# A change to a kernel

A Trainium2 kernel in raw Bass. Each change is traced through the code before it is run; then its result is given, and at the end why.

## The inputs

From the reference program:

~~~python
D_MODEL = 2048
BATCH = 1
SEQ = 256
DEPTH = 1
GRID_W = 64
CTX_LEN = 256
EPS = 1e-6
CONV_DIM = D_MODEL // 2
CONV_WIDTH = 31
SGU_DIM = D_MODEL // 2
SGU_CHUNK = 128
SGU_GROUPS = SGU_DIM // 128
NA_HEAD_DIM = 64
NA_HEADS = (D_MODEL // 2) // NA_HEAD_DIM
NA_DIM = NA_HEADS * NA_HEAD_DIM
NA_KH = 8
NA_KW = 16
N_BRANCH = 3
D_FF = 4 * D_MODEL
Q_OFF = 2 * CONV_DIM + 2 * SGU_DIM
K_OFF = Q_OFF + NA_DIM
V_OFF = K_OFF + NA_DIM
G_OFF = V_OFF + NA_DIM
IN_DIM = G_OFF + N_BRANCH * D_MODEL
NEG_INF = -1e30
DEPTH_2 = 2
DSW_HEADS = 8
DSW_HEAD_DIM = D_MODEL // 16
DSW_WIDTH = DSW_HEADS * DSW_HEAD_DIM
DSW_PATTERNS = ((128, 1), (512, 4), (2048, 16))
DSW_BLOCK = 128
GLA_HEADS = 4
GLA_DK = D_MODEL // 16
GLA_DV = D_MODEL // 8
GLA_QK_WIDTH = GLA_HEADS * GLA_DK
GLA_WIDTH = GLA_HEADS * GLA_DV
GLA_RANK = 16
GLA_TAU = 16.0
S5_WIDTH = D_MODEL // 2
S5_GROUP = 16
S5_GROUPS = S5_WIDTH // S5_GROUP
S5_STATE = 64
S5_DT_MIN = 1e-3
S5_DT_MAX = 1e-1
HGRN_HEADS = 8
CHUNK = 64
def setup_inputs(seed=0):
    out = dict(first_inputs(seed))
    for name, value in second_inputs(seed + 1).items():
        if name != "x":
            out[name + "_2"] = value
    return out
def setup_inputs(seed=0):
    import zlib
    import numpy as np
    out = dict(_drawn_inputs(seed))
    spreads = {}
    factors = {'b_in': 5.337,
     'conv_b': 8.0,
     'conv_ln_g': 3.045,
     'conv_ln_b': 8.0,
     'sgu_ln_b': 8.0,
     'na_rpb': 3.451,
     'b_o': 4.946,
     'b_ff1': 3.814,
     'b_ff2': 4.899,
     's5_b_glu_2': 3.553,
     'sgu_ln_g': 3.409}
    for name, (base, spread) in spreads.items():
        noise = np.random.default_rng([zlib.crc32(name.encode()), seed]).standard_normal(out[name].shape)
        drawn = base * np.exp(spread * noise) if base else spread * noise
        out[name] = jnp.asarray(drawn.astype(out[name].dtype))
    for name, factor in factors.items():
        out[name] = (out[name] * factor).astype(out[name].dtype)
    return out
~~~

## The kernel

This version passes the check below. Parts that the changes do not touch are left out, as marked.

~~~python
from contextlib import ExitStack, contextmanager
import numpy as np
import concourse.bass as bass
import concourse.mybir as mybir
F32 = mybir.dt.float32
I32 = mybir.dt.int32
ACT = mybir.ActivationFunctionType
ALU = mybir.AluOpType
AX_X = mybir.AxisListType.X
ds = bass.ds
P = 128
D = 2048
KT = D // P
HW = D // 2
HT = HW // P
T = 256
FF = 4 * D
EPS = 1e-6
# ... lines 19 to 24 left out
DRS = 15
DCS = 31
PADW = 127
# ... lines 28 to 30 left out
A1, A2, SU, SV, WQ, WK, WV, WG = 0, 1024, 2048, 3072, 4096, 5120, 6144, 7168
PACKS = (
    (("b_in", 104), ("norm1_g", 16), ("conv_b", 8)),
    (("b_mod", 96), ("norm2_g", 16), ("b_o", 16)),
# ... lines 35 to 39 left out
COL = {}
for _n, _pack in enumerate(PACKS):
# ... lines 42 to 45 left out
STREAM = (
    ("mod", "w_mod", 0, 24, 16, 128),
    ("q", "w_in", WQ, 2, 16, 128), ("k", "w_in", WK, 2, 16, 128), ("v", "w_in", WV, 2, 16, 128),
# ... lines 49 to 51 left out
    ("gate_sgu", "w_in", WG + D, 4, 16, 128), ("out_sgu", "w_sgu_out", 0, 2, 8, 256),
    ("gate_att", "w_in", WG + 2 * D, 4, 16, 128), ("out_att", "w_na_out", 0, 2, 8, 256),
# ... lines 54 to 69 left out
    def __init__(self, sem, step=1):
        self.sem, self.step, self.n, self.round, self.per = sem, step, 0, None, 0
    def up(self):
        self.n += 1
        return self.step
    def now(self, more=0):
        n = (self.n + more) * self.step
        return n if self.round is None else self.round * (self.per * self.step) + n
    def next(self):
        self.n += 1
        return self.now()
# ... lines 81 to 86 left out
        yield i
    for c, k in per.items():
        assert c.n - start[c] == k, (c.sem, c.n - start[c], k)
        c.round, c.n = None, start[c] + n * k
def program(nc, dram, out):
    ctx = ExitStack()
    with ctx:
# ... lines 94 to 100 stand in the diff
        ones = sb("ones", [P, P])
        mirror = sb("mirror", [P, P])
        cvec = sb("cvec", [P, KT, 2])
        gain = sb("gain", [P, 3, KT])
        taps = sb("taps", [P, HT, 32])
        bq = sb("bq", [P, HT])
        small = sb("small", [P, 16])
        s5p = sb("s5p", [P, 12, 32])
        padrow = sb("padrow", [120, 2, PADW])
        psum = ctx.enter_context(nc.psum_tensor("psum", [P, 8, 512], F32))
        bias_rows = nc.dram_tensor("bias_rows", (NHEAD, DRS, PADW), F32).ap()
        def at(off, *shape):
            n = int(np.prod(shape))
            v = arena[:, off:off + n]
            if len(shape) == 2:
                return v.rearrange("p (a b) -> p a b", a=shape[0])
            if len(shape) == 3:
                return v.rearrange("p (a b c) -> p a b c", a=shape[0], b=shape[1])
            return v
        X = at(0, KT, T)
        H = at(4096, KT, 2 * T)
        H2 = at(4096, KT, T)
        FIN = at(4096, KT, T)
# ... lines 124 to 129 stand in the diff
        TAPN = at(20992, HW)
        SQ1 = at(12288, KT, T)
        NQ, NK = at(12288, HT, T), at(14336, HT, 2 * T)
        NV = at(18432, 4, HW)
        ATT = at(22528, HT, T)
        VROW = at(22528, HW)
        BIAS = at(24576, NHEAD, 6, GRID)
        ST_Q, ST_K = at(30720, T), at(30976, 2 * T)
        ST_V = at(31488, 4, P)
        ST_B = at(34048, 4, T)
        PR = [at(32000, 512), at(32512, 512)]
        PT = [at(33024, 512), at(33536, 512)]
        GATE = at(12288, KT, T)
# ... lines 143 to 145 left out
        MEAN = at(21488, T)
        ZU, ZV = at(24576, HT, T), at(26624, HT, T)
        VT = at(28672, 2, HW)
        WST = at(30720, HT, P)
# ... lines 150 to 152 left out
        RS = at(21232, T)
        WMASK = at(34048 - GRID, GRID)
        HID = at(12288, FF // P, T)
        RELU = at(34048, 4, T)
# ... lines 157 to 161 left out
        GATE2 = at(19456, KT, T)
        Y = at(23552, KT, T)
# ... lines 164 to 174 left out
        Y5P = at(8192, KT, T)
        QD, FD = at(22528, HT, T), at(24576, HT, T)
        ID = at(20480, 2, HW)
        GATE3 = at(34048, KT, T)
# ... lines 179 to 187 left out
        GLA = {"QL": at(4096, LEVELS + 1, 512), "KL": at(8704, LEVELS + 1, 512), "D": at(27648, 512),
               "F": at(28160, 512), "V": at(29696, 2, 512),
               "A": at(30720, LEVELS, P), "SC": at(31744, 2, 3, P), "SQ": at(4096, HT, T)}
        HG = {"QL": at(4096, LEVELS + 1, 512), "KL": at(8704, LEVELS + 1, 512), "D": at(28672, 512),
# ... lines 192 to 201 left out
        def sem(name):
            if name not in sems:
                sems[name] = ctx.enter_context(nc.semaphore(name))
            return sems[name]
# ... lines 206 to 210 left out
        def col(name, k=0, n=1):
            return cols[:, COL[name] + k:COL[name] + k + n]
        def over(ap, n, axis=1):
            a = ap.unsqueeze(axis)
            shape = [int(v) for v in a.shape]
            shape[axis] = n
            return a.broadcast_to(shape)
        def full(c, b):
            return f"bank{b}_full_for_{c}"
        def free(c, b):
            return f"bank{b}_read_by_{c}"
        @block.sync
        def _(sp):
# ... lines 224 to 226 left out
            for name, array, c0, turns, kt, width in STREAM:
                w = dram[array].rearrange("(k p) n -> p k n", p=P)
                def load(i, s, wait):
                    if wait:
                        sp.wait_ge(sem(f"slot{s}_used"), n[f"slot{s}_used"].next())
                    if name == "mod":
                        src = w[:, 4 * s:4 * s + 4, ds(i * 512, 512)]
                    elif kt == 64:
                        src = w[:, 16 * s:16 * s + 16, ds(i * width, width)]
                    else:
                        src = w[:, :, ds(i * 4 * width + (c0 + s * width), width)]
                    dst = ring[:, s, :].rearrange("p (k n) -> p k n", n=512 if name == "mod" else width)
                    sp.dma_start(dst, src).then_inc(sem(f"load_slot{s}"), 16)
# ... lines 240 to 254 left out
            sp.dma_start(out.rearrange("(t p) n -> p t n", p=P), at(12288, 2, D)).then_inc(sem("load_result"), 16)
            sp.wait_ge(sem("load_result"), 16)
        @block.tensor
        def _(pe):
# ... lines 259 to 265 left out
            def leave(ins, s):
                ins.then_inc(sem(f"slot{(s + 3) % 4}_used"), 1)
# ... lines 268 to 292 left out
            def token_major(name, x, toks, c, bias=None):
                def body(i, s):
                    w = slot(s, P)
                    take(s, c)
                    for t in range(toks):
                        o = psum[:, s, t * P:(t + 1) * P]
                        for k in range(KT):
                            mm = pe.matmul(o, x[:, k, t * P:(t + 1) * P], w[:, k, :], start=(k == 0),
                                           stop=(k == KT - 1 and bias is None))
# ... lines 302 to 307 left out
            def turn(pieces, b, c):
                take(b, c)
                for k, (piece, off) in enumerate(pieces):
# ... lines 311 to 313 left out
            def sum_rows(src, b, c, tiles):
                take(b, c)
                for k in range(tiles):
                    mm = pe.matmul(psum[:, b, 0:T], ones[:, :], src[:, k, :], start=(k == 0), stop=(k == tiles - 1))
                mm.then_inc(sem(full(c, b)), n[full(c, b)].up())
# ... lines 319 to 327 left out
            for q, (nat, what) in enumerate(((XN, "load_x"), (CN, "load_ctx"))):
                pe.wait_ge(sem(what), n[what].next())
                for k in range(0, KT, 2):
# ... lines 331 to 334 left out
            with rounds(pe, ROUNDS["mod"] // 2, per):
                for g in range(2):
                    take(g, "act")
                    for s in range(4):
                        w = slot(s, 512)
                        for k in range(4):
                            mm = pe.matmul(psum[0:2, g, :], cvec[:, 4 * s + k, :], w[:, k, :], start=(s == k == 0),
                                           stop=(s == k == 3))
# ... lines 343 to 356 stand in the diff
            units = [(h, b) for h in range(2) for b in range(2)]
            def attend(turns, nunits, scores, keys, values, dst_bank):
                per = {n["heads_staged"]: 1, n["probs_ready"]: nunits, n["probs_turned"]: nunits,
                       n[full("dve", dst_bank)]: 1}
                for b in range(2):
                    per[n[full("dve", 4 + b)]] = nunits // 2
                    per[n[full("act", 6 + b)]] = nunits // 2
# ... lines 364 to 390 left out
            def layer_norm(z, sq):
                pe.wait_ge(sem("ln_in"), n["ln_in"].next())
                sum_rows(z, 4, "dve", HT)
                pe.wait_ge(sem("squares_ready"), n["squares_ready"].next())
                sum_rows(sq, 5, "dve", HT)
            stationary("a2", H, "act")
            stationary("a1", H, "dve")
            stationary("su", H, "act")
            stationary("sv", H, "act")
# ... lines 400 to 418 left out
            stationary("gate_conv", H, "act")
# ... lines 420 to 422 left out
            stationary("gate_sgu", H, "act")
            pe.wait_ge(sem("sgu_ready"), n["sgu_ready"].next())
            stationary("out_sgu", ZU, "dve")
            stationary("gate_att", H, "act")
# ... lines 427 to 429 left out
            def rms(sq, tiles):
                pe.wait_ge(sem("squares_ready"), n["squares_ready"].next())
                sum_rows(sq, 4, "dve", tiles)
                pe.wait_ge(sem("normed"), n["normed"].next())
            rms(SUMSQ, 1)
# ... lines 435 to 448 left out
            rms(SUMSQ, 1)
            rms(SQ1, KT)
# ... lines 451 to 458 left out
            for k in range(KT):
                mm = pe.matmul(psum[0:16, 4, 0:T], GLW[:, 16 * k:16 * k + 16], H2[:, k, :], start=(k == 0),
                               stop=(k == KT - 1))
# ... lines 462 to 510 left out
            def head_norm(src, heads, each, sq):
                pe.wait_ge(sem("squares_ready"), n["squares_ready"].next())
# ... lines 513 to 525 left out
            rms(SUMSQ, 1)
# ... lines 527 to 572 left out
            pe.wait_ge(sem("squares_ready"), n["squares_ready"].next())
            sum_rows(SUMSQ, 4, "dve", 1)
            pe.wait_ge(sem("normed"), n["normed"].next())
            for t in range(2):
                for k in range(0, KT, 4):
                    turn([(FIN[:, k + m, t * P:(t + 1) * P], m * P) for m in range(4)], (k // 4) % 4, "act")
        @block.scalar
        def _(act):
            n = Counts()
            A = act.activation
            def settled(name):
                for b in range(4):
                    act.wait_ge(sem(free("act", b)), n[free("act", b)].now())
                act.sem_inc(sem(name), n[name].up())
            def begin():
                for b in range(8):
                    act.sem_inc(sem(free("act", b)), n[free("act", b)].up())
            def load(dst, src, name):
                act.dma_start(dst, src).then_inc(sem(name), 16)
# ... lines 592 to 607 left out
            for j in (3, 1, 0, 2, 4):
                r0 = 0
                for name, rows in PACKS[j]:
                    src = dram[name]
                    load(PACK[j][r0:r0 + rows, :], src.rearrange("(r p) -> r p", p=P), "load_packs")
# ... lines 613 to 616 left out
            load(VROW[0:1, :], dram["b_in"][WV:WV + HW].rearrange("(a n) -> a n", a=1), "load_vrow")
            for q in range(2):
                for k in range(0, KT, 2):
                    b = (k // 2) % 4
                    act.wait_ge(sem(full("act", b)), n[full("act", b)].next())
                    src = psum[:, b, :].rearrange("p (a t) -> p a t", a=2)
                    dst = (X, C)[q][:, k:k + 2, :]
                    ins = act.activation(dst, src, ACT.Copy)
                    ins.then_inc(sem(free("act", b)), n[free("act", b)].up())
            settled("x_turned")
            act.wait_ge(sem("packs_turned"), n["packs_turned"].next())
            for q, name in enumerate(("c", "c_ctx")):
                A(cvec[:, :, q], col(name, 0, KT), ACT.Silu).then_inc(sem("scalar_step"), n["scalar_step"].up())
                act.wait_ge(sem("scalar_step"), n["scalar_step"].now())
            act.sem_inc(sem("cvec_ready"), n["cvec_ready"].up())
            per = {n[f("act", b)]: 1 for b in range(2) for f in (full, free)}
            with rounds(act, ROUNDS["mod"] // 2, per) as i:
                for g in range(2):
                    act.wait_ge(sem(full("act", g)), n[full("act", g)].next())
                    A(MODROW[0:2, ds(i * 1024 + g * 512, 512)], psum[0:2, g, :], ACT.Copy).then_inc(
                        sem(free("act", g)), n[free("act", g)].up())
            settled("mod_rows")
            def root(what=RS):
# ... lines 640 to 646 stand in the diff
                                      psum[:, s, 0:toks * P].rearrange("p (t c) -> p t c", t=toks), ACT.Copy)
            def tiles(name, dst, func, bias=None, scale=1.0):
                def fn(i, s):
                    for m in range(WIDE[name]):
                        k = i * (4 * WIDE[name]) + (s * WIDE[name] + m)
                        kw = {} if bias is None else {"bias": bias[0][:, ds(i * (4 * WIDE[name]) + (
                            s * WIDE[name] + m + bias[1]), 1)]}
                        ins = A(one(dst, k), psum[:, s, m * T:(m + 1) * T], func, scale=scale, **kw)
                    return ins
                return fn
            emit("q", tiles("q", NQ, ACT.Identity, (bq, 0), 0.125))
            emit("k", lambda i, s: A(one(NK, i * 4 + s), psum[:, s, :], ACT.Identity,
                                     bias=cols[:, ds(i * 4 + (COL["b_in"] + WK // P + s), 1)]))
            emit("v", tokens(NV, 4))
            settled("qkv_ready")
            def softmax_rounds(turns, nunits, probs, turned, width):
# ... lines 663 to 666 left out
                with rounds(act, turns, per):
# ... lines 668 to 674 left out
                    for u in range(nunits):
# ... lines 676 to 682 left out
                        act.sem_inc(sem(free("act", b)), n[free("act", b)].up())
# ... lines 684 to 687 left out
            emit("a2", tiles("a2", CV, ACT.Sigmoid, (cols, COL["b_in"] + A2 // P)))
            settled("sig_ready")
            emit("su", tiles("su", ZU, ACT.Gelu_apprx_tanh, (cols, COL["b_in"] + SU // P)))
            emit("sv", tiles("sv", ZV, ACT.Gelu_apprx_tanh, (cols, COL["b_in"] + SV // P)))
            settled("uv_ready")
            for q in range(2):
                act.wait_ge(sem(full("act", 6 + q)), n[full("act", 6 + q)].next())
                ins = A(WST[:, 4 * q:4 * q + 4, :], psum[:, 6 + q, :].rearrange("p (g q) -> p g q", g=4), ACT.Copy)
                ins.then_inc(sem("sgu_turned"), n["sgu_turned"].up())
                act.wait_ge(sem("sgu_turned"), n["sgu_turned"].now())
                act.sem_inc(sem(free("act", 6 + q)), n[free("act", 6 + q)].up())
            root()
            for j in range(0, HT, 2):
                b = (j // 2) % 4
                act.wait_ge(sem(full("act", b)), n[full("act", b)].next())
                ins = A(VT[:, :, j * P:(j + 2) * P], psum[:, b, :].rearrange("p (t m) -> p t m", t=2), ACT.Copy)
                ins.then_inc(sem("sgu_turned"), n["sgu_turned"].up())
                act.wait_ge(sem("sgu_turned"), n["sgu_turned"].now())
                act.sem_inc(sem(free("act", b)), n[free("act", b)].up())
            def gate(name, k0):
                emit(name, tiles(name, GATE, ACT.Sigmoid, (cols, COL["b_in"] + (WG + k0) // P)))
                settled("gate_ready")
            gate("gate_conv", 0)
            root()
# ... lines 712 to 715 left out
            gate("gate_sgu", D)
            act.wait_ge(sem("gate_used"), n["gate_used"].next())
            gate("gate_att", 2 * D)
            root()
# ... lines 720 to 722 left out
            def ff1(i, s):
                act.wait_ge(sem("hidden_taken"), n["hidden_taken"].next())
                ins = A(RELU[:, s, :], psum[:, s, 0:T], ACT.Relu, bias=cols[:, ds(i * 4 + (COL["b_ff1"] + s), 1)])
                ins.then_inc(sem("hidden_raw"), n["hidden_raw"].up())
# ... lines 727 to 729 left out
            root()
            root()
# ... lines 732 to 739 left out
            act.sem_inc(sem(free("act", 4)), n[free("act", 4)].up())
# ... lines 741 to 749 left out
            root(GLA["SQ"][:, 0:4, :])
            root()
# ... lines 752 to 755 left out
            for q, name in enumerate(("s5_b_re_2", "s5_b_im_2")):
                load(S5BN[:, q, :, :], dram[name].rearrange("(j a) p h -> (a p) j h", a=2), "load_s5b")
            for q, name in enumerate(("s5_c_re_2", "s5_c_im_2")):
# ... lines 759 to 790 left out
            root(HG["SQ"])
            root()
            OUTB = at(12288, 2, D)
            act.wait_ge(sem("y_used"), n["y_used"].next())
            for t in range(2):
                for k in range(0, KT, 4):
# ... lines 797 to 802 left out
            act.sem_inc(sem("result_ready"), 1)
        @block.gpsimd
        def _(pool):
# ... lines 806 to 831 left out
            for h in range(NHEAD):
                for r in range(2):
                    src = bass.AP(bias_rows.tensor, h * DRS * PADW + (5 - r) * PADW,
                                  [[1, GRID], [PADW, 6], [1, GRID]])
                    pool.dma_start(BIAS[64 * r:64 * r + 64, h, :, :], src).then_inc(sem("load_bias"), 16)
# ... lines 837 to 865 left out
        def _(v):
            n = Counts()
            for b in range(8):
                v.sem_inc(sem(free("dve", b)), 1)
# ... lines 870 to 885 left out
                rows = sum(r for _, r in PACKS[j])
                v.tensor_copy(cols[:, j * P:j * P + rows], psum[:, j, 0:rows]).then_inc(
                    sem(free("dve", j)), n[free("dve", j)].up())
                v.wait_ge(sem(free("dve", j)), n[free("dve", j)].now())
            v.sem_inc(sem("packs_turned"), n["packs_turned"].up())
            v.wait_ge(sem(full("dve", 5)), n[full("dve", 5)].next())
# ... lines 892 to 926 stand in the diff
                    v.sem_inc(sem("squares_ready"), n["squares_ready"].up())
                else:
                    v.tensor_tensor(SQ1, src, src, ALU.mult).then_inc(
                        sem("squares_ready"), n["squares_ready"].up())
                    v.wait_ge(sem("squares_ready"), n["squares_ready"].now())
                finish_root(b, D)
                if shift is not None:
                    v.tensor_tensor(SQ1, src, over(RS, KT), ALU.mult).then_inc(
                        sem("vector_step"), n["vector_step"].up())
                    v.wait_ge(sem("vector_step"), n["vector_step"].now())
                for k in range(KT):
                    if shift is None:
                        ins = v.scalar_tensor_tensor(out=dst[:, k, :], in0=src[:, k, :], scalar=a(k), in1=RS,
                                                     op0=ALU.mult, op1=ALU.mult)
                    else:
                        ins = v.tensor_scalar(dst[:, k, :], SQ1[:, k, :], a(k), shift(k), ALU.mult, ALU.add)
# ... lines 943 to 951 stand in the diff
            bv = at(24576, NHEAD * 6, GRID)
            v.tensor_tensor(bv, bv, over(WMASK, NHEAD * 6), ALU.add).then_inc(
                sem("vector_step"), n["vector_step"].up())
            v.wait_ge(sem("vector_step"), n["vector_step"].now())
            v.wait_ge(sem("qkv_ready"), n["qkv_ready"].next())
            def softmax_rounds(turns, nunits, stage, add, weigh, probs, dst, dst_bank, steps, width):
                per = {n["vector_step"]: steps, n["scores_max"]: nunits, n["exp_done"]: nunits,
# ... lines 959 to 963 left out
                with rounds(v, turns, per) as i:
                    stage(i)
                    def top(u):
                        b = 4 + u % 2
                        v.wait_ge(sem(full("dve", b)), n[full("dve", b)].next())
                        add(i, u, b)
                        v.tensor_reduce(small[:, u % 2:u % 2 + 1], psum[:, b, 0:width], AX_X, ALU.max).then_inc(
                            sem("vector_step"), n["vector_step"].up())
                        v.wait_ge(sem("vector_step"), n["vector_step"].now())
# ... lines 973 to 976 left out
                    for u in range(nunits):
# ... lines 978 to 981 left out
                        v.reciprocal(small[:, 6 + u % 2:7 + u % 2], small[:, 4 + u % 2:5 + u % 2]).then_inc(
# ... lines 983 to 1000 left out
            v.sem_inc(sem("att_ready"), n["att_ready"].up())
            v.memset(U[:, :, 0:PAD], 0.0)
            v.memset(U[:, :, T + PAD:T + 2 * PAD], 0.0).then_inc(sem("vector_step"), n["vector_step"].up())
            v.wait_ge(sem("vector_step"), n["vector_step"].now())
            v.wait_ge(sem("sig_ready"), n["sig_ready"].next())
            def glu_in(i, s):
                v.scalar_tensor_tensor(out=U[:, ds(i * 4 + s, 1), PAD:PAD + T].rearrange("p a t -> p (a t)"),
                                               in0=psum[:, s, 0:T],
                                               scalar=cols[:, ds(i * 4 + (COL["b_in"] + A1 // P + s), 1)],
                                               in1=one(CV, i * 4 + s), op0=ALU.add, op1=ALU.mult).then_inc(
# ... lines 1011 to 1013 left out
            def layer_norm(z, sq, g, b_):
                v.sem_inc(sem("ln_in"), n["ln_in"].up())
                v.wait_ge(sem(full("dve", 4)), n[full("dve", 4)].next())
                v.tensor_scalar(MEAN, psum[:, 4, 0:T], 1.0 / HW, None, ALU.mult).then_inc(
                    sem(free("dve", 4)), n[free("dve", 4)].up())
                v.wait_ge(sem(free("dve", 4)), n[free("dve", 4)].now())
                v.tensor_tensor(z, z, over(MEAN, HT), ALU.subtract).then_inc(
                    sem("vector_step"), n["vector_step"].up())
                v.wait_ge(sem("vector_step"), n["vector_step"].now())
                v.tensor_tensor(sq, z, z, ALU.mult).then_inc(sem("squares_ready"), n["squares_ready"].up())
                v.wait_ge(sem("squares_ready"), n["squares_ready"].now())
                finish_root(5, HW)
                v.tensor_tensor(z, z, over(RS, HT), ALU.mult).then_inc(sem("vector_step"), n["vector_step"].up())
                v.wait_ge(sem("vector_step"), n["vector_step"].now())
                for k in range(HT):
                    ins = v.tensor_scalar(z[:, k, :], z[:, k, :], col(g, k), col(b_, k), ALU.mult, ALU.add)
                ins.then_inc(sem("vector_step"), n["vector_step"].up())
                v.wait_ge(sem("vector_step"), n["vector_step"].now())
            v.wait_ge(sem("uv_ready"), n["uv_ready"].next())
            layer_norm(ZV, SQ, "sgu_ln_g", "sgu_ln_b")
            v.sem_inc(sem("ln_out"), n["ln_out"].up())
# ... lines 1035 to 1040 left out
            v.sem_inc(sem("sgu_ready"), n["sgu_ready"].up())
            for k in range(HT):
                v.tensor_scalar(CV[:, k, :], U[:, k, 0:T], taps[:, k, 0:1], col("conv_b", k), ALU.mult,
                                        ALU.add).then_inc(sem("vector_step"), n["vector_step"].up())
            with rounds(v, TAPS - 1, {n["vector_step"]: HT}) as j:
                for k in range(HT):
                    v.wait_ge(sem("vector_step"), n["vector_step"].now(1 - HT))
                    v.scalar_tensor_tensor(out=CV[:, k, :], in0=U[:, k, ds(j + 1, T)],
                                                   scalar=taps[:, k, ds(j + 1, 1)], in1=CV[:, k, :], op0=ALU.mult,
                                                   op1=ALU.add).then_inc(sem("vector_step"), n["vector_step"].up())
            v.wait_ge(sem("vector_step"), n["vector_step"].now())
            layer_norm(CV, SQ, "conv_ln_g", "conv_ln_b")
            v.sem_inc(sem("conv_normed"), n["conv_normed"].up())
            def branch(name, first):
                v.wait_ge(sem("gate_ready"), n["gate_ready"].next())
                def fn(i, s):
# ... lines 1057 to 1062 left out
                    else:
                        v.tensor_tensor(g, p, g, ALU.mult).then_inc(sem(free("dve", s)), n[free("dve", s)].up())
                        v.wait_ge(sem(free("dve", s)), n[free("dve", s)].now())
                        v.tensor_tensor(m, m, g, ALU.add).then_inc(sem("vector_step"), n["vector_step"].up())
                        v.wait_ge(sem("vector_step"), n["vector_step"].now())
                evac(name, fn, steps=0 if first else 4)
                v.sem_inc(sem("gate_used"), n["gate_used"].up())
# ... lines 1070 to 1072 left out
            v.sem_inc(sem("mixed"), n["mixed"].up())
            def residual(m0, bias):
                def fn(i, s):
                    v.tensor_scalar(TMP[:, 0, :], psum[:, s, 0:T],
                                            cols[:, ds(i * 4 + (COL[bias] + s), 1)],
                                            mod[:, ds(i * 4 + (m0 + s), 1), 0:1].rearrange("p a b -> p (a b)"),
                                            ALU.add, ALU.mult).then_inc(sem(free("dve", s)), n[free("dve", s)].up())
                    v.wait_ge(sem(free("dve", s)), n[free("dve", s)].now())
                    x = one(X, i * 4 + s)
                    v.tensor_tensor(x, x, TMP[:, 0, :], ALU.add).then_inc(sem("vector_step"), n["vector_step"].up())
                    v.wait_ge(sem("vector_step"), n["vector_step"].now())
                    square(x)
                return fn
            no_squares()
            evac("o", residual(32, "b_o"), steps=12)
            rms_norm(X, H2, 4, lambda k: gain[:, 2, k:k + 1], lambda k: mod[:, 48 + k, 0:1])
            for s in range(4):
                v.sem_inc(sem("hidden_taken"), n["hidden_taken"].up())
# ... lines 1091 to 1096 left out
            v.sem_inc(sem("hidden_ready"), n["hidden_ready"].up())
            no_squares()
            per = {n["vector_step"]: 6} | {n[f("dve", b)]: 1 for f in (full, free) for b in range(2)}
            with rounds(v, ROUNDS["ff2"] // 2, per) as i:
                for q in range(2):
                    v.wait_ge(sem(full("dve", q)), n[full("dve", q)].next())
                    v.tensor_scalar(TMP2, psum[:, q, 0:T], cols[:, ds(i * 2 + (COL["b_ff2"] + q), 1)],
                                            mod[:, ds(i * 2 + (80 + q), 1), 0:1].rearrange("p a b -> p (a b)"),
                                            ALU.add, ALU.mult).then_inc(sem(free("dve", q)), n[free("dve", q)].up())
                    v.wait_ge(sem(free("dve", q)), n[free("dve", q)].now())
                    x = one(X, i * 2 + q)
                    v.tensor_tensor(x, x, TMP2, ALU.add).then_inc(sem("vector_step"), n["vector_step"].up())
                    v.wait_ge(sem("vector_step"), n["vector_step"].now())
# ... lines 1110 to 1114 left out
            v.tensor_copy(MASK, DIFF).then_inc(sem("vector_step"), n["vector_step"].up())
            v.wait_ge(sem("vector_step"), n["vector_step"].now())
            v.tensor_scalar(CNT, MASK, float(P), None, ALU.is_le).then_inc(sem("vector_step"), n["vector_step"].up())
            v.wait_ge(sem("vector_step"), n["vector_step"].now())
            for w in (3, 15):
                v.tensor_scalar(DIFF2, DIFF, w, None, ALU.bitwise_and).then_inc(
                    sem("vector_step"), n["vector_step"].up())
                v.wait_ge(sem("vector_step"), n["vector_step"].now())
                v.scalar_tensor_tensor(out=CNT, in0=DIFF2, scalar=0.0, in1=CNT, op0=ALU.is_equal, op1=ALU.add).then_inc(
                    sem("vector_step"), n["vector_step"].up())
                v.wait_ge(sem("vector_step"), n["vector_step"].now())
            v.scalar_tensor_tensor(out=CNT, in0=MASK, scalar=0.0, in1=CNT, op0=ALU.is_ge, op1=ALU.mult).then_inc(
                sem("vector_step"), n["vector_step"].up())
            v.wait_ge(sem("vector_step"), n["vector_step"].now())
            v.tensor_scalar(MASK, CNT, 0.0, NEG, ALU.is_equal, ALU.mult).then_inc(
                sem("vector_step"), n["vector_step"].up())
            v.wait_ge(sem("vector_step"), n["vector_step"].now())
            v.tensor_tensor(IDX[:, 0, :], IDX[:, 0, :], IDX[:, 1, :], ALU.bitwise_xor).then_inc(
                sem("vector_step"), n["vector_step"].up())
            v.wait_ge(sem("vector_step"), n["vector_step"].now())
            v.tensor_copy(IDXF[:, 0, :], IDX[:, 0, :]).then_inc(sem("vector_step"), n["vector_step"].up())
            v.wait_ge(sem("vector_step"), n["vector_step"].now())
            v.tensor_scalar(IDXF[:, 1, :], IDX[:, 2, :], 0.0, None, ALU.is_gt).then_inc(
                sem("vector_step"), n["vector_step"].up())
            v.wait_ge(sem("vector_step"), n["vector_step"].now())
            v.tensor_copy(LMASK[:, 0, :], ident[:, :]).then_inc(sem("vector_step"), n["vector_step"].up())
            v.wait_ge(sem("vector_step"), n["vector_step"].now())
# ... lines 1142 to 1145 left out
                    sem("vector_step"), n["vector_step"].up())
                v.wait_ge(sem("vector_step"), n["vector_step"].now())
                v.scalar_tensor_tensor(out=LMASK[:, l, :], in0=IDXF[:, 0, :], scalar=2 * s, in1=LMASK[:, l, :],
                                          op0=ALU.is_lt, op1=ALU.mult).then_inc(
                    sem("vector_step"), n["vector_step"].up())
                v.wait_ge(sem("vector_step"), n["vector_step"].now())
            for q in range(2):
# ... lines 1153 to 1155 left out
                for m in range(2):
                    v.tensor_scalar(g[:, m, :], p[:, m, :], col("gla_b_gate_2", 2 * q + m), None, ALU.add).then_inc(
                        sem("vector_step"), n["vector_step"].up())
                    v.wait_ge(sem("vector_step"), n["vector_step"].now())
# ... lines 1160 to 1164 left out
            v.sem_inc(sem("decay_in"), n["decay_in"].up())
            v.wait_ge(sem("decay_ln"), n["decay_ln"].next())
            v.tensor_tensor(GG3, GG3, GTMP3, ALU.add).then_inc(sem("decay_in"), n["decay_in"].up())
# ... lines 1168 to 1174 left out
            def dil_mask(i, u, b):
                v.tensor_tensor(psum[:, b, 0:T], psum[:, b, 0:T], MASK[:, u, :], ALU.add).then_inc(
                    sem("vector_step"), n["vector_step"].up())
                v.wait_ge(sem("vector_step"), n["vector_step"].now())
            def dil_weigh(u):
                v.tensor_tensor(DP[u], DP[u], CNT[:, u, :], ALU.mult).then_inc(
                    sem("vector_step"), n["vector_step"].up())
                v.wait_ge(sem("vector_step"), n["vector_step"].now())
                v.tensor_reduce(small[:, 4 + u:5 + u], DP[u], AX_X, ALU.add).then_inc(
                    sem("vector_step"), n["vector_step"].up())
                v.wait_ge(sem("vector_step"), n["vector_step"].now())
            softmax_rounds(HT, 2, dil_stage, dil_mask, dil_weigh, DP, Y, 0, 8, 256)
            def linear_attention(turns, nv, f, q_of, g_of, k_of, v_of, dst, steps):
# ... lines 1188 to 1195 left out
                with rounds(v, turns, per) as i:
# ... lines 1197 to 1201 left out
                    v.memset(Ff, 1.0).then_inc(sem("vector_step"), n["vector_step"].up())
                    v.wait_ge(sem("vector_step"), n["vector_step"].now())
                    for l in range(1, LEVELS + 1):
                        s = 2 ** (l - 1)
                        v.tensor_tensor(KL[:, l, :], k, Ff, ALU.mult).then_inc(
                            sem("vector_step"), n["vector_step"].up())
                        ins = v.tensor_tensor(QL[:, l, :], q, Dd, ALU.mult)
                        if l == LEVELS:
                            ins.then_inc(sem("levels_ready"), n["levels_ready"].up())
                            v.wait_ge(sem("levels_ready"), n["levels_ready"].now())
                            break
                        ins.then_inc(sem("vector_step"), n["vector_step"].up())
                        v.wait_ge(sem("vector_step"), n["vector_step"].now(-1))
# ... lines 1215 to 1218 left out
                                        ALU.mult).then_inc(sem("vector_step"), n["vector_step"].up())
                        v.wait_ge(sem("vector_step"), n["vector_step"].now())
                        v.tensor_tensor(dv[:, :, 1, :], dv[:, :, 1, :], dv[:, :, 0, s - 1:s].broadcast_to(shape),
                                        ALU.mult).then_inc(sem("vector_step"), n["vector_step"].up())
                        v.wait_ge(sem("vector_step"), n["vector_step"].now())
                    for h in range(2):
                        for b in range(2):
# ... lines 1226 to 1232 left out
                            v.tensor_reduce(f["SC"][:, h, b, :], f["A"].rearrange("p l i -> p i l"), AX_X, ALU.add).then_inc(
                                sem("vector_step"), n["vector_step"].up())
                            v.wait_ge(sem("vector_step"), n["vector_step"].now())
# ... lines 1236 to 1239 left out
                        v.sem_inc(sem("head_scores"), n["head_scores"].up())
# ... lines 1241 to 1256 left out
            def head_norm(y, heads, each, sq, name):
                v.tensor_tensor(sq, y, y, ALU.mult).then_inc(sem("squares_ready"), n["squares_ready"].up())
                v.wait_ge(sem("squares_ready"), n["squares_ready"].now())
                for h in range(0, heads, 2):
                    b = (h // 2) % 4
                    v.wait_ge(sem(full("dve", b)), n[full("dve", b)].next())
                    v.tensor_scalar(sq[:, h:h + 2, :], psum[:, b, :].rearrange("p (m t) -> p m t", m=2),
                                            1.0 / (each * P), EPS, ALU.mult, ALU.add).then_inc(
                        sem(free("dve", b)), n[free("dve", b)].up())
                    v.wait_ge(sem(free("dve", b)), n[free("dve", b)].now())
                v.sem_inc(sem("norm_var"), n["norm_var"].up())
                v.wait_ge(sem("norm_std"), n["norm_std"].next())
                v.reciprocal(sq[:, 0:heads, :], sq[:, 0:heads, :]).then_inc(sem("vector_step"), n["vector_step"].up())
                v.wait_ge(sem("vector_step"), n["vector_step"].now())
                for h in range(heads):
                    for e in range(each):
                        k = h * each + e
                        ins = v.scalar_tensor_tensor(out=y[:, k, :], in0=y[:, k, :], scalar=col(name, k),
                                                     in1=sq[:, h, :], op0=ALU.mult, op1=ALU.mult)
                ins.then_inc(sem("vector_step"), n["vector_step"].up())
                v.wait_ge(sem("vector_step"), n["vector_step"].now())
            head_norm(Y[:, HT:KT, :], 4, 2, GLA["SQ"], "gla_norm_g_2")
            v.tensor_tensor(Y, Y, GATE2, ALU.mult).then_inc(sem("vector_step"), n["vector_step"].up())
            v.wait_ge(sem("vector_step"), n["vector_step"].now())
            v.sem_inc(sem("y_ready"), n["y_ready"].up())
            def add_in(i, s):
                x = one(X, i * 4 + s)
                v.tensor_tensor(x, psum[:, s, 0:T], x, ALU.add).then_inc(sem(free("dve", s)), n[free("dve", s)].up())
# ... lines 1285 to 1289 left out
            v.sem_inc(sem("y_used"), n["y_used"].up())
            n["load_s5"].n += 3
            v.wait_ge(sem("load_s5"), n["load_s5"].now())
            v.tensor_copy(S5N[0:32, 2 * P:3 * P].rearrange("p (a b) -> p a b", a=2),
                             over(S5DT[0:32, :], 64, 2)).then_inc(sem("dt_spread"), n["dt_spread"].up())
# ... lines 1295 to 1299 left out
            v.sem_inc(sem("s5_dt"), n["s5_dt"].up())
# ... lines 1301 to 1303 left out
                v.tensor_tensor(o, a, b, op).then_inc(sem("vector_step"), n["vector_step"].up())
                v.wait_ge(sem("vector_step"), n["vector_step"].now())
            TT(col5(3), col5(0), col5(2), ALU.mult)
            TT(col5(4), col5(1), col5(2), ALU.mult)
            v.tensor_scalar(col5(10), col5(4), 1.0 / TWO_PI, ROUND, ALU.mult, ALU.add).then_inc(
                sem("vector_step"), n["vector_step"].up())
            v.wait_ge(sem("vector_step"), n["vector_step"].now())
            v.tensor_scalar(col5(10), col5(10), ROUND, None, ALU.subtract).then_inc(
                sem("vector_step"), n["vector_step"].up())
            v.wait_ge(sem("vector_step"), n["vector_step"].now())
            for part in (6.28125, 0.0019350051879882812, 3.019916050561823e-07):
                v.scalar_tensor_tensor(out=col5(4), in0=col5(10), scalar=-part, in1=col5(4), op0=ALU.mult,
                                          op1=ALU.add).then_inc(sem("vector_step"), n["vector_step"].up())
                v.wait_ge(sem("vector_step"), n["vector_step"].now())
            v.tensor_scalar(col5(5), col5(4), 3.1415925, -3.1415925, ALU.min, ALU.max).then_inc(
                sem("vector_step"), n["vector_step"].up())
            v.wait_ge(sem("vector_step"), n["vector_step"].now())
            v.scalar_tensor_tensor(out=col5(4), in0=col5(5), scalar=-1.0, in1=col5(5), op0=ALU.mult, op1=ALU.max).then_inc(
                sem("vector_step"), n["vector_step"].up())
            v.wait_ge(sem("vector_step"), n["vector_step"].now())
            v.tensor_scalar(col5(4), col5(4), -1.0, TWO_PI / 4, ALU.mult, ALU.add).then_inc(
                sem("vector_step"), n["vector_step"].up())
            v.wait_ge(sem("vector_step"), n["vector_step"].now())
            v.sem_inc(sem("s5_dt"), n["s5_dt"].up())
# ... lines 1328 to 1333 left out
            v.reciprocal(col5(10), col5(10)).then_inc(sem("vector_step"), n["vector_step"].up())
# ... lines 1335 to 1351 left out
            for c in range(2):
                for a in range(2):
# ... lines 1354 to 1363 left out
                    v.tensor_tensor(o, o, t, ALU.subtract if c == 0 else ALU.add).then_inc(
                        sem("vector_step"), n["vector_step"].up())
                    v.wait_ge(sem("vector_step"), n["vector_step"].now())
                v.sem_inc(sem("b_ready"), n["b_ready"].up())
# ... lines 1368 to 1388 left out
            def times(o_re, o_im, a_re, a_im, b_re, b_im, t):
# ... lines 1390 to 1399 left out
                v.tensor_tensor(o_im, o_im, t, ALU.add).then_inc(sem("vector_step"), n["vector_step"].up())
# ... lines 1401 to 1414 left out
            v.sem_inc(sem("s5_tables"), n["s5_tables"].up())
            def advance(dst, src, a_re, a_im, ta, tb):
                v.tensor_tensor(ta, src, a_re, ALU.mult).then_inc(sem("vector_step"), n["vector_step"].up())
                v.tensor_tensor(tb, src, a_im, ALU.mult).then_inc(sem("vector_step"), n["vector_step"].up())
                v.wait_ge(sem("vector_step"), n["vector_step"].now(-1))
                v.tensor_tensor(dst, dst, ta, ALU.add).then_inc(sem("vector_step"), n["vector_step"].up())
# ... lines 1421 to 1423 left out
                v.tensor_tensor(dst[:, 1], dst[:, 1], tb[:, 0], ALU.add).then_inc(
# ... lines 1425 to 1427 left out
            for half in range(2):
# ... lines 1429 to 1449 left out
                v.sem_inc(sem("states_ready"), n["states_ready"].up())
                for q in range(4):
                    ut = 4 * half + q
                    v.wait_ge(sem(full("dve", 4 + q % 2)), n[full("dve", 4 + q % 2)].next())
                    v.scalar_tensor_tensor(out=Y5[:, ut, :], in0=SU5[:, ut, :], scalar=col("s5_d_2", ut),
                                                   in1=psum[:, 4 + q % 2, 0:T], op0=ALU.mult, op1=ALU.add).then_inc(
                        sem(free("dve", 4 + q % 2)), n[free("dve", 4 + q % 2)].up())
                    v.wait_ge(sem(free("dve", 4 + q % 2)), n[free("dve", 4 + q % 2)].now())
            v.sem_inc(sem("s5_sum"), n["s5_sum"].up())
            v.wait_ge(sem("s5_gelu"), n["s5_gelu"].next())
            v.wait_ge(sem("cd_ready"), n["cd_ready"].next())
            v.sem_inc(sem("glu_in"), n["glu_in"].up())
# ... lines 1462 to 1471 left out
            v.tensor_tensor(s5p[:, 0, 0:HT], small[:, 0:HT], small[:, HT:16], ALU.add).then_inc(
                sem("vector_step"), n["vector_step"].up())
            v.wait_ge(sem("vector_step"), n["vector_step"].now())
            v.reciprocal(s5p[:, 0, 0:HT], s5p[:, 0, 0:HT]).then_inc(sem("vector_step"), n["vector_step"].up())
            v.wait_ge(sem("vector_step"), n["vector_step"].now())
            v.tensor_tensor(s5p[:, 1, 0:16].rearrange("p (a b) -> p a b", a=2),
                               small[:, 0:16].rearrange("p (a b) -> p a b", a=2), over(s5p[:, 0, 0:HT], 2), ALU.mult).then_inc(
                sem("vector_step"), n["vector_step"].up())
            v.wait_ge(sem("vector_step"), n["vector_step"].now())
            v.tensor_tensor(s5p[:, 2, 0:HT], s5p[:, 1, 0:HT], s5p[:, 1, HT:16], ALU.add).then_inc(
# ... lines 1482 to 1486 left out
            v.tensor_scalar(s5p[:, 3, 0:HT], s5p[:, 2, 0:HT], -1.0, 1.0, ALU.mult, ALU.add).then_inc(
                sem("vector_step"), n["vector_step"].up())
            v.wait_ge(sem("vector_step"), n["vector_step"].now())
            for k in range(HT):
                ins = v.tensor_scalar(FD[:, k, :], FD[:, k, :], s5p[:, 3, k:k + 1], s5p[:, 2, k:k + 1], ALU.mult,
                                      ALU.add)
            ins.then_inc(sem("vector_step"), n["vector_step"].up())
# ... lines 1494 to 1507 left out
            v.tensor_tensor(Y5P[:, HT:KT, :], YD, GATE3[:, HT:KT, :], ALU.mult).then_inc(
# ... lines 1509 to 1513 left out
            v.sem_inc(sem("y_used"), n["y_used"].up())
# ... lines 1515 to 1531 left out
def kernel(**inputs):
# ... lines 1533 to 1536 left out
    dram = {n: nc.dram_tensor(n, a.shape, F32, kind="ExternalInput").ap() for n, a in arrays.items()}
# ... lines 1538 to 1541 left out
~~~

## The check

Each version is built for the chip and then run in the instruction-level simulator with its race detector on. The run must end, and the outputs must be finite and agree with the reference within bounds. A version can fail by a data race, a semaphore race, a deadlock, NaN or inf, wrong values, a read of memory that it has not written, or a refusal by the build. The simulator fills memory that was never written with NaN and refuses most reads of bytes that still belong to an earlier tile.

## Change 1, to the kernel above

~~~diff
--- before.py
+++ after.py
@@ -94,7 +94,7 @@
         def sb(name, shape, dt=F32):
             return ctx.enter_context(nc.sbuf_tensor(name, shape, dt))
         ring = sb("ring", [P, 4, 2048])
-        arena = sb("arena", [P, 38656])
+        arena = sb("arena", [P, 38912])
         cols = sb("cols", [P, len(PACKS) * P])
         mod = sb("mod", [P, 96, 2])
         ident = sb("ident", [P, P])
@@ -124,6 +124,7 @@
         C = at(34048, KT, T)
         MIX = at(34048, KT, T)
         SUMSQ, SQT = at(38144, 1, T), at(38400, T)
+        SUMSQ_C = at(38656, 1, T)
         MODROW = at(4096, 96 * P)
         XN, CN = at(12288, 2, D), at(16384, 2, D)
         PACK = [at(20480 + P * n, P) for n in range(4)] + [at(22016, P)]
@@ -343,14 +344,14 @@
                             if k == 0:
                                 leave(mm, s)
                     mm.then_inc(sem(full("act", g)), n[full("act", g)].up())
+            for q, total in enumerate((SUMSQ, SUMSQ_C)):
+                pe.wait_ge(sem("squares_ready"), n["squares_ready"].next())
+                sum_rows(total, 4 + q, "dve", 1)
             pe.wait_ge(sem("mod_rows"), n["mod_rows"].next())
             turn([(MODROW[0:2, j * P:(j + 1) * P], 2 * j) for j in range(96)], 4, "dve")
-            for q in range(2):
-                pe.wait_ge(sem("squares_ready"), n["squares_ready"].next())
-                sum_rows(SQ1, 4 + q, "dve", KT)
-            n["normed"].n += 2
-            pe.wait_ge(sem("normed"), n["normed"].now())
+            pe.wait_ge(sem("normed"), n["normed"].next())
             stationary("q", H, "act")
+            pe.wait_ge(sem("normed"), n["normed"].next())
             stationary("k", H, "act", N=2 * T, columns=slice(0, 2 * T))
             pe.wait_ge(sem("load_vrow"), n["load_vrow"].next())
             token_major("v", H, 4, "act", VROW)
@@ -640,7 +641,7 @@
                 act.wait_ge(sem("norm_var"), n["norm_var"].next())
                 A(what, what, ACT.Sqrt).then_inc(sem("norm_std"), n["norm_std"].up())
             root()
-            root()
+            root(MEAN)
             act.wait_ge(sem("bq_ready"), n["bq_ready"].next())
             def tokens(dst, toks=2):
                 return lambda i, s: A(dst[:, :, ds(i * 512 + s * P, P)],
@@ -892,35 +893,22 @@
             v.tensor_copy(taps[:, :, 0:TAPS], psum[:, 5, 0:256].rearrange("p (a b) -> p a b", a=HT)[:, :, 0:TAPS]).then_inc(
                 sem(free("dve", 5)), n[free("dve", 5)].up())
             v.wait_ge(sem(free("dve", 5)), n[free("dve", 5)].now())
-            v.wait_ge(sem(full("dve", 4)), n[full("dve", 4)].next())
-            v.tensor_tensor(mod[:, :, :], psum[:, 4, 0:192].rearrange("p (a c) -> p a c", c=2),
-                            over(col("b_mod", 0, 96), 2, 2), ALU.add).then_inc(
-                sem(free("dve", 4)), n[free("dve", 4)].up())
-            v.wait_ge(sem(free("dve", 4)), n[free("dve", 4)].now())
-            for g, (m0, q, name) in enumerate(((16, 0, "norm1_g"), (16, 1, "norm1_g"), (64, 0, "norm2_g"))):
-                v.scalar_tensor_tensor(out=gain[:, g, :], in0=mod[:, m0:m0 + KT, q], scalar=1.0, in1=col(name, 0, KT),
-                                          op0=ALU.add, op1=ALU.mult).then_inc(
-                    sem("vector_step"), n["vector_step"].up())
-                v.wait_ge(sem("vector_step"), n["vector_step"].now())
-            v.tensor_scalar(bq[:, :], col("b_in", WQ // P, HT), 0.125, None, ALU.mult).then_inc(
-                sem("bq_ready"), n["bq_ready"].up())
-            v.wait_ge(sem("bq_ready"), n["bq_ready"].now())
-            def finish_root(b, count):
+            def finish_root(b, count, rs=RS):
                 v.wait_ge(sem(full("dve", b)), n[full("dve", b)].next())
-                v.tensor_scalar(RS, psum[:, b, 0:T], 1.0 / count, EPS, ALU.mult, ALU.add).then_inc(
+                v.tensor_scalar(rs, psum[:, b, 0:T], 1.0 / count, EPS, ALU.mult, ALU.add).then_inc(
                     sem("norm_var"), n["norm_var"].up())
                 v.wait_ge(sem("norm_var"), n["norm_var"].now())
                 v.wait_ge(sem("norm_std"), n["norm_std"].next())
-                v.reciprocal(RS, RS).then_inc(sem(free("dve", b)), n[free("dve", b)].up())
+                v.reciprocal(rs, rs).then_inc(sem(free("dve", b)), n[free("dve", b)].up())
                 v.wait_ge(sem(free("dve", b)), n[free("dve", b)].now())
-            def square(x):
+            def square(x, total=SUMSQ):
                 v.tensor_tensor(SQT, x, x, ALU.mult).then_inc(sem("vector_step"), n["vector_step"].up())
                 v.wait_ge(sem("vector_step"), n["vector_step"].now())
-                v.tensor_tensor(SUMSQ[:, 0, :], SUMSQ[:, 0, :], SQT, ALU.add).then_inc(
+                v.tensor_tensor(total[:, 0, :], total[:, 0, :], SQT, ALU.add).then_inc(
                     sem("vector_step"), n["vector_step"].up())
                 v.wait_ge(sem("vector_step"), n["vector_step"].now())
-            def no_squares():
-                v.memset(SUMSQ, 0.0).then_inc(sem("vector_step"), n["vector_step"].up())
+            def no_squares(total=SUMSQ):
+                v.memset(total, 0.0).then_inc(sem("vector_step"), n["vector_step"].up())
                 v.wait_ge(sem("vector_step"), n["vector_step"].now())
             def rms_norm(src, dst, b, a, shift, summed=True):
                 if summed:
@@ -943,9 +931,35 @@
                 ins.then_inc(sem("normed"), n["normed"].up())
                 v.wait_ge(sem("normed"), n["normed"].now())
             v.wait_ge(sem("x_turned"), n["x_turned"].next())
-            for q, src in enumerate((X, C)):
-                rms_norm(src, H[:, :, q * T:(q + 1) * T], 4 + q, lambda k: gain[:, q, k:k + 1],
-                         lambda k: mod[:, k, q:q + 1], summed=False)
+            for src, total in ((X, SUMSQ), (C, SUMSQ_C)):
+                no_squares(total)
+                for k in range(KT):
+                    square(src[:, k, :], total)
+                v.sem_inc(sem("squares_ready"), n["squares_ready"].up())
+            for q, rs in enumerate((RS, MEAN)):
+                finish_root(4 + q, D, rs)
+            v.wait_ge(sem(full("dve", 4)), n[full("dve", 4)].next())
+            v.tensor_tensor(mod[:, :, :], psum[:, 4, 0:192].rearrange("p (a c) -> p a c", c=2),
+                            over(col("b_mod", 0, 96), 2, 2), ALU.add).then_inc(
+                sem(free("dve", 4)), n[free("dve", 4)].up())
+            v.wait_ge(sem(free("dve", 4)), n[free("dve", 4)].now())
+            for g, (m0, q, name) in enumerate(((16, 0, "norm1_g"), (16, 1, "norm1_g"), (64, 0, "norm2_g"))):
+                v.scalar_tensor_tensor(out=gain[:, g, :], in0=mod[:, m0:m0 + KT, q], scalar=1.0, in1=col(name, 0, KT),
+                                          op0=ALU.add, op1=ALU.mult).then_inc(
+                    sem("vector_step"), n["vector_step"].up())
+                v.wait_ge(sem("vector_step"), n["vector_step"].now())
+            v.tensor_scalar(bq[:, :], col("b_in", WQ // P, HT), 0.125, None, ALU.mult).then_inc(
+                sem("bq_ready"), n["bq_ready"].up())
+            v.wait_ge(sem("bq_ready"), n["bq_ready"].now())
+            for q, (src, rs) in enumerate(((X, RS), (C, MEAN))):
+                v.tensor_tensor(SQ1, src, over(rs, KT), ALU.mult).then_inc(
+                    sem("vector_step"), n["vector_step"].up())
+                v.wait_ge(sem("vector_step"), n["vector_step"].now())
+                for k in range(KT):
+                    ins = v.tensor_scalar(H[:, k, q * T:(q + 1) * T], SQ1[:, k, :], gain[:, q, k:k + 1],
+                                          mod[:, k, q:q + 1], ALU.mult, ALU.add)
+                ins.then_inc(sem("normed"), n["normed"].up())
+                v.wait_ge(sem("normed"), n["normed"].now())
             n["load_bias"].n += 32
             v.wait_ge(sem("load_bias"), n["load_bias"].now())
             v.wait_ge(sem("window_mask"), n["window_mask"].next())
~~~

### Trace

1. The hunks, in order.
- `arena` grows from 38656 to 38912 floats, 1 KiB more per partition.
- New `SUMSQ_C = at(38656, 1, T)`.
- TensorE: two `sum_rows(total, 4 + q, "dve", 1)` into banks 4 and 5, each behind `squares_ready`, now precede the `mod_rows` wait and the `turn` of `MODROW` into bank 4. The wait for two `normed` splits into one before "q" and one before "k".
- ScalarE: the second `root()` becomes `root(MEAN)`; `norm_var`, `norm_std`.
- VectorE: the `mod`, `gain`, `bq` block is removed; `finish_root`, `square`, `no_squares` gain a buffer argument.
- VectorE: squares of X and C summed into `SUMSQ` and `SUMSQ_C`, roots into `RS` and `MEAN`, the moved block, then two passes writing halves of `H` through `SQ1`.

2. Space and bounds. `SUMSQ_C` covers 38656 to 38912, exactly the new end, beyond `SQT` (38400 to 38656) and `C` (34048 to 38144). Bytes per partition of the printed tensors: `ring` 32768, `arena` 155648, `mod` 768, three square tensors 1536, `cvec` 128, `gain` 192, `taps` 1024, `bq` 32, `small` 64, `s5p` 1536, `padrow` 1016, together 194712. `cols` costs 512 per pack, with five packs named in `(3, 1, 0, 2, 4)`: 197272. The Trainium skill (SBUF — State Buffer) gives about 208 KiB usable, 212992 bytes, so some 15 KiB remain.

3. First writers. `no_squares(total)` zeroes each sum and waits on `vector_step`; `square` waits after both instructions. `squares_ready` reaches 1 after X and 2 after C, both by `sem_inc` behind a completed wait. TensorE waits for 1, then 2, and reads `total[:, 0, :]`, shape [128, 256]. Two increments and two waits, as before the change.

4. Banks 4 and 5. Does the reordering break the counts? TensorE now fills bank 4 for "dve" twice: row sum, then `MODROW` turn. VectorE consumes `full("dve", 4)` in `finish_root(4, D, RS)` and then in the `mod` add, the same order. `free("dve", 4)` rises at the reciprocal, then at the `mod` add. The body of `take` is left out; `sum_rows` and `turn` both begin with `take(b, c)`. Bank 5 follows the `taps` copy, which raised `free("dve", 5)`. Fill and free counts are unchanged per bank.

5. Is there a cycle? VectorE's squares need only `x_turned`, which ScalarE raises before the mod rounds. TensorE runs the mod rounds, sums bank 4 and bank 5. ScalarE does `settled("mod_rows")`, `root()`, `root(MEAN)`, then waits `bq_ready`. VectorE: `norm_var` 1, `norm_std` 1, `norm_var` 2, `norm_std` 2, freeing banks 4 and 5. TensorE turns into bank 4, VectorE forms `mod`, `gain`, `bq`, raises `bq_ready`, then `normed` 1 and 2. Every wait is met by something earlier in this chain.

6. `MEAN = at(21488, T)` covers 21488 to 21744 and `RS` covers 21232 to 21488. `TAPN = at(20992, HW)` covers 20992 to 22016 and overlaps both. TensorE's reading of `TAPN` is in lines left out, but its product is bank 5, and VectorE passed `v.wait_ge(sem(full("dve", 5)), ...)` before the `taps` copy, ahead of both `finish_root` writes. `PACK` 0 to 3 end at 20992 and `PACK[4]` starts at 22016, so neither is touched.

7. `MEAN` lives longer than the write: it is last read in pass q = 1 by `v.tensor_tensor(SQ1, src, over(rs, KT), ALU.mult)`. `NV = at(18432, 4, HW)` spans 18432 to 22528 and covers it, but "v" is emitted only after TensorE has passed `normed` 2 and run "k". That wait closes it.

8. The removed wait. Before the change TensorE ran `n["normed"].n += 2` and waited for value 2 before `stationary("q", H, "act")`. Now "q" starts at `normed` 1. What does "q" touch while VectorE runs pass q = 1? TensorE reads `H`. The body of `stationary` is left out; "k" passes `columns=slice(0, 2 * T)`, "q" passes none, and ScalarE takes T columns per tile. On that reading "q" uses the first half, written in pass 0.

9. The evacuation of "q". `emit("q", tiles("q", NQ, ACT.Identity, (bq, 0), 0.125))` writes `one(dst, k)` with `NQ = at(12288, HT, T)`. The stream entry is `("q", "w_in", WQ, 2, 16, 128)`: two turns of four slots, k = 4i + s. Tile 0 goes to 12288 to 12544, tile 4 to 13312 to 13568, tile 7 to 14080 to 14336. `SQ1 = at(12288, KT, T)` spans 12288 to 16384, so `NQ` tile k is exactly `SQ1[:, k, :]` for k = 0 to 7.

10. Pass q = 1 on VectorE, straight after `v.wait_ge(sem("normed"), n["normed"].now())` at value 1: `tensor_tensor` writes all of `SQ1`, 12288 to 16384; then `tensor_scalar` reads `SQ1[:, k, :]` for k = 0, 1, up to 15; `normed` reaches 2 only on the last. Does anything hold ScalarE's write of `NQ` tile 0 behind these? ScalarE's printed wait before the emit is `bq_ready`, raised before pass 0. The body of `emit` is left out; the printed evacuations wait on `full("act", b)`, which TensorE raises after matmuls that follow `normed` 1 only. In the other direction, VectorE's pass 1 waits only on `vector_step` and `normed`, both its own; its first wait on ScalarE's output is `qkv_ready`, later.

11. So from `normed` 1 two chains run apart: TensorE to ScalarE writing 12288 to 14336, and VectorE writing and reading 12288 to 16384. The old wait for value 2 was the only printed line joining them, and ScalarE's diff adds no `normed` wait. The Trainium skill (Trainium Architecture — The Big Picture) states that engines are ordered only through semaphores and that unsynchronised access to the same memory is a hazard. The write-write and write-read pairs are unordered on every schedule. If ScalarE lands first, queries are overwritten; if it lands in the middle, the context half of `H` is built from query values.

12. Remaining places. `NK` (14336 to 18432) also overlaps `SQ1`, but "k" follows `normed` 2. `H` overlaps `MODROW` at 4096; VectorE writes `H` after waiting `full("dve", 4)` for the turn that read `MODROW`. `SQ1` overlaps `XN`, whose readers finished before `x_turned`. `gain`, `mod` and `bq` are written before their first reads. Operands are SBUF floats or one PSUM input on VectorE, all legal. The `normed` waits of TensorE total two, so later counts hold.

13. Weighing. The build should accept the kernel, no wait is unmet, and the arithmetic is the same normalisation. The first fault met is that of steps 9 to 11: ScalarE's write of `NQ` against VectorE's write and reads of `SQ1` in pass q = 1, with no semaphore between them. Wrong values depend on timing and would come later. The forecast is a data race reported at the "q" evacuation.

Verdict before the run: it fails with a data race (chance of passing: 4 in 100).

### Result

The version failed with a data race.

~~~text
RaceCondition: Single-core race (core 0)
WRITE(arena) without proper synchronization with prior op READ(arena) which is DVE instruction #100, but this WRITE is only synchronized with DVE instructions through #98.
Prior Instruction I-7534 : DVE TensorScalarPtr wait:S[vector_step]>=71 out=[dt.float32@arena_set+4352:[[38912, 128], [1, 256]]] in=[dt.float32@arena_set+12288:[[38912, 128], [1, 256]], dt.float32@gain_set+16:[[48, 128], [1, 1]], dt.float32@mod_set+1:[[192, 128], [1, 1]]] op0=AluOpType.mult reverse0=False op1=AluOpType.add reverse1=False apply_transpose=False is_tensor_scalar_addr=False is_scalar_tensor_tensor=False is_tensor_tensor_scan=False negate_second_output=False 
Current Instruction I-5573 : ACT Activation out=[dt.float32@arena_set:R[Activation_tmp_5571][[38912, 128], [1, 256]]] in=[dt.float32@psum_set:[[4096, 128], [1, 256]], dt.float32@bq_set:R[Activation_tmp_5563][[8, 128], [1, 1]], 0.125, 0] func=ActivationFunctionType.Identity  update:S[bank0_read_by_act]++1
~~~

## Trying a fix

Steps 9 to 11 found it. DVE #100 reads `SQ1` at 12288 and writes `H` at 4352, pass q = 1; I-5573 is the `NQ` evacuation, ordered only through #98. A repair needs pass-1 scratch off `NQ`; `C`, read nowhere later in printed lines, can hold it.

~~~diff
--- before.py
+++ after.py
@@ -952,10 +952,10 @@
                 sem("bq_ready"), n["bq_ready"].up())
             v.wait_ge(sem("bq_ready"), n["bq_ready"].now())
-            for q, (src, rs) in enumerate(((X, RS), (C, MEAN))):
-                v.tensor_tensor(SQ1, src, over(rs, KT), ALU.mult).then_inc(
+            for q, (src, rs, tmp) in enumerate(((X, RS, SQ1), (C, MEAN, C))):
+                v.tensor_tensor(tmp, src, over(rs, KT), ALU.mult).then_inc(
                     sem("vector_step"), n["vector_step"].up())
                 v.wait_ge(sem("vector_step"), n["vector_step"].now())
                 for k in range(KT):
-                    ins = v.tensor_scalar(H[:, k, q * T:(q + 1) * T], SQ1[:, k, :], gain[:, q, k:k + 1],
+                    ins = v.tensor_scalar(H[:, k, q * T:(q + 1) * T], tmp[:, k, :], gain[:, q, k:k + 1],
                                           mod[:, k, q:q + 1], ALU.mult, ALU.add)
                 ins.then_inc(sem("normed"), n["normed"].up())
~~~

Pass 0 finishes with `SQ1` before `normed` 1; pass 1 then uses 34048 to 38144, clear of `NQ`. Its squares were finished earlier, so scaling `C` in place loses nothing. Space and semaphore counts stay the same. The risk lies in left-out lines: a writer of `C`'s range not held behind `normed` 2, or `stationary` reading the context half of `H` for "q". Both look unlikely, so a pass is expected. Chance of passing: 88 in 100.

The patched version passed the check.

The run confirms that scratch in `C` for pass 1 removes the race and that "q" may still start at `normed` 1; a chip did not run it. It cures the fault, adds no wait and gives up only the values of `C`. "A repair needs pass-1 scratch off `NQ`" is too strong: a ScalarE wait for `normed` 2 before the "q" evacuation would order the pair too; TensorE could still start "q" at `normed` 1, but the evacuation would wait for pass 1.

## Why change 1 failed

The deciding rule is in the Trainium skill (Trainium Architecture — The Big Picture): engines are ordered only through semaphores. The overlap of `NQ` and `SQ1` also stands in the kernel before the change, where the wait after `n["normed"].n += 2` held "q" until both passes ended. A chip is exposed too: queries could be overwritten, or read as context values (not run).

The trace in hindsight. Steps 8 to 11 decided it: the split `normed` wait, then `NQ` tile k lying on `SQ1[:, k, :]` for k = 0 to 7.

Left-out lines carried step 4 (`take`), step 6 (TensorE's read of `TAPN`), step 8 (`stationary`), step 9 (`WIDE`, `one`) and step 10 (`emit`). The message bears out steps 9 and 10: the write is 256 columns wide, comes from bank 0 and is not ordered behind pass 1. Of the two pairs in step 11, it reports the write after the read. The patched version keeps the lines of steps 4 to 8, apart from the scratch name in the line that step 7 quotes, and the simulator raised nothing there. The trace named no second fault, and the run showed none.

To carry over. When a wait is split so that a consumer starts after the first of two passes, list the offsets that the early consumer and its evacuation read and write. Compare them with every view that the second pass still writes or reads in the shared arena. Where two on different engines overlap and at least one side writes, a semaphore must order them, or one must move.
